# A change to a kernel

A Trainium2 kernel in raw Bass. Each change is traced through the code before it is run; then its result is given, and at the end why.

## The inputs

From the reference program:

~~~python
D_MODEL = 1024
BATCH = 1
SEQ = 256
DEPTH = 2
N_MEM = 256
HEAD_DIM = 64
EPS = 1e-6
MASK_VALUE = -1e9
LB_FLOOR = 1e-30
FOX_W = D_MODEL // 4
FOX_H = FOX_W // HEAD_DIM
FOX_BLOCK = 128
HG_W = D_MODEL // 4
HG_H = HG_W // HEAD_DIM
HG_K = HEAD_DIM
HG_V = HEAD_DIM
HG_CHUNK = 64
M2_W = D_MODEL // 2
M2_P = HEAD_DIM
M2_H = M2_W // M2_P
M2_G = 2
M2_N = 128
M2_CONV = 4
M2_CHUNK = 128
M2_CONV_CH = M2_W + 2 * M2_G * M2_N
D_MIX = FOX_W + HG_W + M2_W
IN_SPLITS = (FOX_W, FOX_W, FOX_W, FOX_H, HG_W, HG_W, HG_W, HG_W, M2_W, M2_CONV_CH, M2_H)
D_IN = 3 * FOX_W + FOX_H + 4 * HG_W + M2_W + M2_CONV_CH + M2_H
XA_H = 4
XA_D = D_MODEL // XA_H
D_FF = 128 * ((8 * D_MODEL // 3 + 127) // 128)
N_EXPERTS = 8
TOP_K = 2
MOE_BLOCK = 128
N_DENSE = (DEPTH + 1) // 2
N_MOE = DEPTH // 2
kernel_name = 'hybrid_fox_hgrn2_ssd_moe_trunk'
~~~

The reference program's inputs, by name, type and shape:

~~~text
x: float32 [1, 256, 1024]
mem: float32 [1, 256, 1024]
mix_norm_w: float32 [2, 1024]
w_in: float32 [2, 1024, 3340]
fox_f_bias: float32 [2, 4]
fox_norm_w: float32 [2, 256]
hg_lb_raw: float32 [2, 256]
hg_norm_w: float32 [2, 256]
m2_conv_w: float32 [2, 4, 1024]
m2_conv_b: float32 [2, 1024]
m2_dt_bias: float32 [2, 8]
m2_a_log: float32 [2, 8]
m2_d: float32 [2, 8]
m2_norm_w: float32 [2, 512]
w_out: float32 [2, 1024, 1024]
xa_norm_w: float32 [2, 1024]
xa_mem_norm_w: float32 [2, 1024]
xa_w_q: float32 [2, 1024, 1024]
xa_w_kv: float32 [2, 1024, 2048]
xa_w_o: float32 [2, 1024, 1024]
ffn_norm_w: float32 [2, 1024]
ffn_w1: float32 [1, 1024, 5632]
ffn_w2: float32 [1, 2816, 1024]
moe_router: float32 [1, 1024, 8]
moe_w1: float32 [1, 8, 1024, 5632]
moe_w2: float32 [1, 8, 2816, 1024]
final_norm_w: float32 [1024]
~~~

## The kernel

This version passes the check below. Parts that the changes do not touch are left out, as marked.

~~~python
from contextlib import ExitStack
import numpy as np
import concourse.bass as bass
from concourse import mybir
ALU = mybir.AluOpType
ACT = mybir.ActivationFunctionType
F32 = mybir.dt.float32
F32R = mybir.dt.float32r
U32 = mybir.dt.uint32
AX = mybir.AxisListType
P = 128
D = 1024
S = 256
NT = S // P
KT = D // P
DEPTH = 2
DFF = 2816
NF = DFF // P
NE = 8
DH = 64
FOX_H, HG_H, M2_H = 4, 4, 8
EPS = 1e-6
FLOOR = 1e-30
NEG = -1e30
LEVELS = (1, 2, 4, 8, 16, 32, 64)
CW = 2048
RING = 4
XRING = 6
HRING = 3
PASSES = 2
LIN = 17
LIN_CHUNKS = 2 * LIN
W1_CHUNKS = NF
W2_CHUNKS = NF // 2
FFN_CHUNKS = W1_CHUNKS + W2_CHUNKS
PROJ = (("hq_hf", "T"), ("gate_small", "R"), ("fq_fk", "T"), ("fv_hi", "R"), ("xbc0", "T"), ("xbc1", "T"),
# ... lines 37 to 43 stand in the diff
              ("fox_b", 4), ("dt_b", 8), ("a_log", 8), ("m2_d", 8))
PCOL = {}
_n = 0
for _l in range(DEPTH):
    for _name, _w in _PER_LAYER:
        PCOL[_name, _l] = (_n, _n + _w)
        _n += _w
for _name, _w in (("lb_raw", 4), ("router", KT * NE), ("final_w", D)):
    PCOL[_name] = (_n, _n + _w)
    _n += _w
NPAR = _n
CCOL = {}
_n = 0
for _name, _w in (("ident", P), ("neg", P), ("upto", P), ("ones", P), ("after", P), ("m2mask", 3 * P),
                  ("before", P), ("restart", 2 * S), ("iota", P), ("minus_half", 20)):
    CCOL[_name] = (_n, _n + _w)
    _n += _w
NCONST = _n
def constants():
    r = np.arange(P)
    upto = (r[:, None] <= r[None, :]).astype(np.float32)
    one = np.ones((P, P), np.float32)
    restart = np.broadcast_to((np.arange(2 * S) % 64 != 0).astype(np.float32), (P, 2 * S))
    parts = [np.eye(P, dtype=np.float32), (upto - np.eye(P)) * NEG, upto, one, (r[:, None] > r[None, :]) * 1.0,
             upto, one, upto, upto - np.eye(P), restart, np.broadcast_to(np.arange(P), (P, P)), np.full((P, 20), -0.5)]
    return np.concatenate([p.astype(np.float32) for p in parts], axis=1)
def level_masks():
    r = np.arange(P)
    masks = [r[:, None] == r[None, :]]
    for half in LEVELS:
        same = (r[:, None] // (2 * half)) == (r[None, :] // (2 * half))
        masks.append(same & ((r[:, None] // half) % 2 == 0) & ((r[None, :] // half) % 2 == 1))
    return np.stack(masks, axis=1).astype(np.uint32).reshape(P, -1)
def build(nc, x, mem, par, con, lvl, lin_w, ffn_w, out):
    groups = []
    for layer in range(DEPTH):
        groups += [(name, layer) for name, _ in PROJ]
# ... lines 81 to 87 left out
    def chunk0(layer, name=None):
        base = layer * (LIN_CHUNKS + FFN_CHUNKS)
        return base + (LIN_CHUNKS if name is None else 2 * PIDX[name])
    MOE0 = chunk0(1)
    with ExitStack() as ctx:
# ... lines 93 to 104 left out
        whi = sb("whi", [P, HRING, CW], F32R)
# ... lines 106 to 135 left out
        def par_(name, layer=None):
# ... lines 137 to 197 left out
        rsum = small_(8)
        rinv = small_(8)
        ssq = small_(20)
        rstd = small_(20)
# ... lines 202 to 301 left out
        def projected(eng, name, layer):
            eng.wait_ge(w_used, chunk0(layer, name) + 2)
# ... lines 304 to 309 left out
        def _(sp):
# ... lines 311 to 317 left out
            for layer in range(DEPTH):
                for c in range(LIN_CHUNKS):
                    load(chunk0(layer, PROJ[0][0]) + c, lin_w[layer * LIN_CHUNKS + c])
                if layer == 0:
                    for c in range(FFN_CHUNKS):
                        load(chunk0(0) + c, ffn_w[0, c])
            sp.wait_ge(w_used, chunk0(1, "xo0") + 1)
# ... lines 325 to 341 left out
        def _(pool):
# ... lines 343 to 346 left out
            for i, n in enumerate(order):
# ... lines 348 to 350 left out
                nc.gpsimd.tensor_tensor(rstd[:, 0:n], ssq[:, 0:n], const("minus_half")[:, 0:n],
                                        ALU.pow).then_inc(rs_ready, 1)
        @block.scalar
        def _(act):
            chain, split = [0], [0]
            def link(ins):
                chain[0] += 1
                ins.then_inc(act_c, 1)
                act.wait_ge(act_c, chain[0])
            def split_to(n):
                while split[0] <= min(n, MOE0 - 1):
                    m = split[0]
                    act.wait_ge(slot_loaded[m % RING], 16 * (m // RING + 1))
                    if m >= HRING:
                        act.wait_ge(w_used, m - HRING + 1)
                    nc.scalar.activation(whi[:, m % HRING, :], raw[:, m % RING, :], ACT.Copy).then_inc(hi_ready, 1)
                    split[0] += 1
            def after(name, layer):
                split_to(chunk0(layer, name) + 1 + HRING)
            split_to(HRING - 1)
# ... lines 371 to 380 left out
            def take(name, layer, *ops):
                after(name, layer)
                projected(act, name, layer)
                b = bank(name, layer)
                for dst, a, z, func, scale, one in ops:
                    src = pb[:, b:b + 2, a:z] if one is None else pb[:, b + one, a:z]
                    ins = nc.scalar.activation(dst, src, func, scale=scale)
                ins.then_inc(lin_act, 1)
            def cols(ap):
                return ap.rearrange("p a s -> p (a s)")
            def tiles(ap):
                return ap.rearrange("p (b a) s -> p b (a s)", b=2)
            act.wait_ge(lbx_ready, 1)
            nc.scalar.activation(lbe, lbe, ACT.Exp).then_inc(lbx_ready, 1)
            for layer in range(DEPTH):
                if layer:
                    act.wait_ge(ffn_added, 1)
                act.dma_start(memrows, mem.rearrange("b (t p) d -> p (b t) d", p=P)).then_inc(mem_in, 16)
                turn_out(norm_no(layer, "mix"), xTh, par_("mix_w", layer))
                take("hq_hf", layer, (cols(hqT), 0, 512, ACT.Silu, 1.0, 0), (cols(hfT), 0, 512, ACT.Copy, 1.0, 1))
                take("gate_small", layer, (gate, 0, 256, ACT.Silu, 1.0, None),
                     (raw12, 256, 268, ACT.Copy, 1.0, None))
                nc.scalar.preload_act_table_set("natural_log_exp_and_others")
                act.wait_ge(x12_ready, layer + 1)
                nc.scalar.activation(aexp, par_("a_log", layer), ACT.Exp)
                nc.scalar.activation(EX12, AX12, ACT.Exp, scale=-1.0).then_inc(e12_ready, 1)
                nc.scalar.activation(hr, cols(hfT), ACT.Exp, scale=-1.0).then_inc(hg_e, 1)
                take("fq_fk", layer, (cols(fqT), 0, 512, ACT.Copy, DH ** -0.5, 0),
                     (cols(fkT), 0, 512, ACT.Copy, 1.0, 1))
                turn_out(norm_no(layer, "mem"), memTh, par_("mem_w", layer))
                take("fv_hi", layer, (vtok, 0, 512, ACT.Copy, 1.0, None))
                act.wait_ge(hg_f, layer + 1)
                nc.scalar.activation(hl, hl, ACT.Ln).then_inc(hg_l, 1)
                act.wait_ge(fox_max, layer + 1)
                for hd in range(FOX_H):
                    for t in range(NT):
                        a, z = (0, P) if t == 0 else (P, 3 * P)
                        i = t * FOX_H + hd
# ... lines 419 to 425 stand in the diff
                        ins = nc.scalar.activation(
# ... lines 427 to 439 stand in the diff
                take("xk0", layer, (tiles(kX[:, 0:4, :]), 0, 512, ACT.Copy, 1.0, None))
                act.wait_ge(m2_t, layer + 1)
                nc.scalar.activation(xs, pb[:, 6:8, :], ACT.Copy).then_inc(m2_xs, 1)
# ... lines 443 to 449 stand in the diff
                after("out0", layer)
                after("out1", layer)
                take("xv1", layer, (vX[:, :, 512:1024], 0, 512, ACT.Copy, 1.0, None))
                turn_out(norm_no(layer, "xa"), xTh, par_("xa_w", layer))
                for i in range(2):
                    take(f"xq{i}", layer, (tiles(qX[:, 4 * i:4 * i + 4, :]), 0, 512, ACT.Copy, 256 ** -0.5, None))
                act.wait_ge(xa_max, layer + 1)
                for hd in range(4):
                    for t in range(NT):
                        i = 2 * hd + t
                        ins = nc.scalar.activation(Px[:, i, :], pb[:, 4 + hd, t * S:(t + 1) * S], ACT.Exp,
                                                   bias=nmax[:, i:i + 1], accum_out=rsum[:, i:i + 1])
                ins.then_inc(xa_p, 1)
                act.wait_ge(xa_pt, 2 * layer + 1)
                nc.scalar.activation(PTx[:, 0:2, :, :].rearrange("p h m s -> p h (m s)"), pb[:, 4:6, :],
                                     ACT.Copy).then_inc(xa_pta, 1)
                act.wait_ge(xa_o, layer + 1)
                nc.scalar.activation(xTh.rearrange("p (b a) s -> p b (a s)", a=2), pb[:, 4:8, :],
                                     ACT.Copy).then_inc(xa_oh, 1)
                after("xo1", layer)
                turn_out(norm_no(layer, "ffn"), xTh, par_("ffn_w", layer))
                if layer == 0:
                    for j in range(NF // 2):
                        split_to(chunk0(0) + 2 * j + 1 + HRING)
                        act.wait_ge(w_used, chunk0(0) + 2 * j + 2)
                        b = 2 * (j % 2)
                        nc.scalar.activation(silu[:, j % 2, :, :], pb[:, b:b + 2, 0:S], ACT.Silu).then_inc(silu_ready, 1)
                        act.wait_ge(g_ready, j + 1)
                        nc.scalar.activation(hTh[:, 2 * j:2 * j + 2, :], gated[:, j % 2, :, :],
                                             ACT.Copy).then_inc(hT_hi, 1)
                    split_to(chunk0(0) + FFN_CHUNKS - 1 + HRING)
            act.wait_ge(rt_d, 1)
            nc.scalar.activation(ge, gd, ACT.Exp).then_inc(rt_e, 1)
            def experts(p):
                def gathered_hi(expert, e):
                    act.wait_ge(gathered, expert + 1)
# ... lines 486 to 498 left out
                with act.Fori(0, NE // 2) as pair:
                    for e in range(2):
# ... lines 501 to 503 left out
                        def split_experts(m):
                            while done[0] <= m:
# ... lines 506 to 509 left out
                                act.wait_ge(w_used, at - HRING + 1)
                                nc.scalar.activation(whi[:, (MOE0 + c) % HRING, :], xraw_slots[c % XRING],
                                                     ACT.Copy).then_inc(hi_ready, 1)
                                done[0] += 1
                        split_experts(HRING - 1)
                        outputs_hi(expert)
                        for j in range(NF // 2):
                            split_experts(2 * j + 1 + HRING)
# ... lines 518 to 525 left out
                        split_experts(W1_CHUNKS + HRING)
# ... lines 527 to 541 left out
        def _(pe):
            ident = const("ident")
            upto, after, before, ones = const("upto"), const("after"), const("before"), const("ones")
# ... lines 545 to 561 left out
            def parts(n):
                return whi[:, n % HRING, :], wlo[:, n % RING, :]
            def project(name, layer, act_in, chunks=(0, 1)):
                g = GI[name, layer]
                prev = groups[g - 2]
                if 0 in chunks and g >= 2 and prev[0] != "w1":
                    pe.wait_ge(lin_dve if by_dve(prev) else lin_act, evac_count(prev))
                b = bank(name, layer)
                for c in chunks:
                    n = chunk0(layer, name) + c
                    pe.wait_ge(lo_ready, n + 1)
                    if PROJ[PIDX[name]][1] == "T":
                        w = [part.rearrange("p (k m) -> p k m", k=KT) for part in parts(n)]
                        for i in range(2):
                            for k in range(KT):
                                mm = split_product(pb[:, b + c, i * S:(i + 1) * S],
                                                   [part[:, k, i * P:(i + 1) * P] for part in w],
                                                   [part[:, k, :] for part in act_in], k == 0, k == KT - 1)
                    else:
                        w = [part.rearrange("p (k m) -> p k m", k=KT // 2) for part in parts(n)]
                        for t in range(NT):
                            for kk in range(KT // 2):
                                k = c * (KT // 2) + kk
                                mm = split_product(pb[:, b + t, :], [part[:, k, t * P:(t + 1) * P] for part in act_in],
                                                   [part[:, kk, :] for part in w], k == 0, k == KT - 1)
                    mm.then_inc(w_used, 1)
            X, M = (xTh, xTl), (memTh, memTl)
            for layer in range(DEPTH):
                turn(norm_no(layer, "mix"))
                pe.wait_ge(xT_lo, norm_no(layer, "mix") + 1)
                project("hq_hf", layer, X)
                project("gate_small", layer, X)
                project("fq_fk", layer, X)
                turn(norm_no(layer, "mem"))
                project("fv_hi", layer, X)
                pe.wait_ge(lin_act, evac_count(("fv_hi", layer)))
                pe.wait_ge(fa_ready, layer + 1)
                pe.wait_ge(xT_lo, norm_no(layer, "mem") + 1)
                for hd in range(FOX_H):
                    r = slice(DH * (hd % 2), DH * (hd % 2) + DH)
                    q, k = fqT[r, hd // 2, :], fkT[r, hd // 2, :]
                    b = pb[:, 4 + hd, :]
                    nc.tensor.matmul(b[:, 0:P], q[:, 0:P], k[:, 0:P], start=True, stop=False)
                    nc.tensor.matmul(b[:, 0:P], AUf[:, 0, hd, :], after, start=False, stop=False)
                    nc.tensor.matmul(b[:, 0:P], ident, const("neg"), start=False, stop=True)
                    nc.tensor.matmul(b[:, P:3 * P], q[:, P:S], k, start=True, stop=False)
                    nc.tensor.matmul(b[:, P:3 * P], AUf[:, 1, hd, :], ones_after, start=False, stop=False)
# ... lines 609 to 615 stand in the diff
                        n = 3 * hd + i
# ... lines 617 to 622 stand in the diff
                    v = vtok[:, :, hd * DH:(hd + 1) * DH]
                    o = pb[:, 7, :].rearrange("p (t h d) -> p t h d", t=NT, h=FOX_H)
                    nc.tensor.matmul(o[:, 0, hd, :], PTf[:, hd, 0, :], v[:, 0, :], start=True, stop=True)
                    nc.tensor.matmul(o[:, 1, hd, :], PTf[:, hd, 1, :], v[:, 0, :], start=True, stop=False)
                    mm = nc.tensor.matmul(o[:, 1, hd, :], PTf[:, hd, 2, :], v[:, 1, :], start=False, stop=True)
                mm.then_inc(fox_o, 1)
                project("xbc1", layer, X, (1,))
                pe.wait_ge(fox_ok, layer + 1)
                NL = len(LEVELS) + 2
                for lv in range(NL):
                    n = layer * NL + lv
                    pe.wait_ge(hg_qk, n + 1)
                    if n >= 2:
                        pe.wait_ge(hg_sel, n - 1)
                    Q = (hqT.rearrange("p a s -> p (a s)") if lv == 0 else Ql[:, lv % 2, :])
                    K = (hk if lv == 0 else Kl[:, lv % 2, :])
                    b = 4 + 2 * (lv % 2)
                    for hd in range(HG_H):
                        r = slice(DH * (hd % 2), DH * (hd % 2) + DH)
                        o = S * (hd // 2)
                        if lv < NL - 1:
                            for t in range(NT):
                                i = 2 * (hd // 2) + t
                                mm = nc.tensor.matmul(pb[:, b + hd % 2, i * P:(i + 1) * P],
                                                      K[r, o + t * P:o + (t + 1) * P], Q[r, o + t * P:o + (t + 1) * P],
                                                      start=True, stop=True)
                        else:
                            i = hd // 2
# ... lines 651 to 660 stand in the diff
                    at = 4 * (hd % 2) + 2 * (hd // 2)
                    o = pb[:, 7, :].rearrange("p (t h d) -> p t h d", t=NT, h=HG_H)
                    nc.tensor.matmul(o[:, 0, hd, :], ScT[:, at, :], v[:, 0, :], start=True, stop=True)
# ... lines 664 to 669 stand in the diff
                    B, C = xcv[:, 4 + g, :], xcv[:, 6 + g, :]
                    nc.tensor.matmul(pb[:, 4 + g, 0:S], B[:, 0:P], C, start=True, stop=True)
                    nc.tensor.matmul(pb[:, 4 + g, S:S + P], B[:, P:S], C[:, P:S], start=True, stop=True)
                for t in range(NT):
                    for c in range(4):
                        mm = nc.tensor.transpose(pb[:, 6 + t, c * P:(c + 1) * P], xcv[:, c, t * P:(t + 1) * P], ident)
                mm.then_inc(m2_t, 1)
                pe.wait_ge(m2_a, layer + 1)
                pe.wait_ge(m2_cb, layer + 1)
# ... lines 679 to 684 stand in the diff
                        b = pb[:, 4 + i, :]
                        nc.tensor.matmul(b[:, 0:2 * P], ALm[:, 0, hd, :], upto_ones, start=True, stop=False)
# ... lines 687 to 693 stand in the diff
                    o = slice(hd * DH, (hd + 1) * DH)
                    nc.tensor.matmul(pb[:, 4, o], Mm[:, hd, 0:P], xh[:, 0, :], start=True, stop=True)
# ... lines 696 to 702 stand in the diff
                project("out0", layer, X)
                project("out1", layer, X)
                project("xv1", layer, M)
                turn(norm_no(layer, "xa"))
                pe.wait_ge(xT_lo, norm_no(layer, "xa") + 1)
                project("xq0", layer, X)
                project("xq1", layer, X)
                pe.wait_ge(lin_act, evac_count(("xq1", layer)))
                for hd in range(4):
                    for t in range(NT):
                        for k in range(2):
                            mm = nc.tensor.matmul(pb[:, 4 + hd, t * S:(t + 1) * S],
                                                  qX[:, 2 * hd + k, t * P:(t + 1) * P], kX[:, 2 * hd + k, :],
                                                  start=(k == 0), stop=(k == 1))
                mm.then_inc(xa_lg, 1)
                pe.wait_ge(xa_pn, layer + 1)
                for hd in range(4):
                    for m in range(2):
                        for t in range(NT):
                            mm = nc.tensor.transpose(pb[:, 4 + hd, m * S + t * P:m * S + (t + 1) * P],
                                                     Px[:, 2 * hd + t, m * P:(m + 1) * P], ident)
                    if hd % 2:
                        mm.then_inc(xa_pt, 1)
                pe.wait_ge(xa_pta, layer + 1)
                pe.wait_ge(xa_ptd, layer + 1)
                for hd in range(4):
                    for k in range(2):
                        for m in range(2):
                            c = hd * 256 + k * P
                            mm = nc.tensor.matmul(pb[:, 4 + hd, k * S:(k + 1) * S], vX[:, m, c:c + P],
                                                  PTx[:, hd, m, :], start=(m == 0), stop=(m == 1))
                mm.then_inc(xa_o, 1)
                pe.wait_ge(xa_ol, layer + 1)
                project("xo0", layer, X)
                project("xo1", layer, X)
                turn(norm_no(layer, "ffn"))
                pe.wait_ge(xT_lo, norm_no(layer, "ffn") + 1)
                if layer == 0:
                    pe.wait_ge(lin_dve, evac_count(("xo1", 0)))
                    for j in range(NF // 2):
# ... lines 743 to 745 left out
                        for i in range(2):
                            n = chunk0(0) + 2 * j + i
                            pe.wait_ge(lo_ready, n + 1)
                            w = [part.rearrange("p (k m) -> p k m", k=KT) for part in parts(n)]
                            for half in range(2):
                                for k in range(KT):
                                    mm = split_product(pb[:, b + i, half * S:(half + 1) * S],
                                                       [part[:, k, half * P:(half + 1) * P] for part in w],
                                                       [part[:, k, :] for part in X], k == 0, k == KT - 1)
                            mm.then_inc(w_used, 1)
                    for c in range(W2_CHUNKS):
                        n = chunk0(0) + W1_CHUNKS + c
# ... lines 758 to 785 left out
            def experts(p):
# ... lines 787 to 811 left out
                with pe.Fori(0, NE // 2) as pair:
                    for e in range(2):
# ... lines 814 to 821 left out
                        def ready(c):
                            pe.wait_ge(lo_ready, expert * FFN_CHUNKS + (MOE0 + c + 1))
                            n = MOE0 + e * FFN_CHUNKS + c
                            return whi[:, n % HRING, :], xlo_slots[(n - MOE0) % XRING]
# ... lines 826 to 875 left out
        def _(dve):
            chain, split = [0], [0]
            V = nc.vector
            def link(ins):
                chain[0] += 1
                ins.then_inc(dve_c, 1)
                dve.wait_ge(dve_c, chain[0])
            def split_to(n):
                while split[0] <= min(n, MOE0 - 1):
                    m = split[0]
                    dve.wait_ge(hi_ready, m + 1)
                    V.tensor_tensor(wlo[:, m % RING, :], raw[:, m % RING, :], whi[:, m % HRING, :].bitcast(F32),
                                    ALU.subtract).then_inc(lo_ready, 1)
                    split[0] += 1
            def after(name, layer):
                split_to(chunk0(layer, name) + 1 + HRING)
# ... lines 892 to 895 left out
            def rstd_of(src, scratch):
                for t in range(NT):
                    ins = V.scalar_tensor_tensor(out=scratch[:, t, :], in0=src[:, t, :], scalar=1.0 / D,
                                                 in1=src[:, t, :], op0=ALU.mult, op1=ALU.mult,
                                                 accum_out=ssq[:, t:t + 1])
                link(ins)
                V.tensor_scalar(ssq[:, 0:NT], ssq[:, 0:NT], EPS, None, ALU.add).then_inc(ss_ready, 1)
                root(NT)
            def normalise(src, scratch):
                rstd_of(src, scratch)
                for t in range(NT):
                    ins = V.tensor_scalar(xn[:, t, :], src[:, t, :], rstd[:, t:t + 1], None, ALU.mult)
# ... lines 908 to 919 left out
            def add_rows(name, layer, half):
                after(name, layer)
# ... lines 922 to 925 left out
            split_to(HRING - 1)
# ... lines 927 to 934 left out
            link(V.reciprocal(lb_s, lb_s))
# ... lines 936 to 943 left out
            for layer in range(DEPTH):
# ... lines 945 to 951 left out
                after("gate_small", layer)
# ... lines 953 to 961 left out
                def convolve(half):
                    after(f"xbc{half}", layer)
                    dve.wait_ge(lin_act, evac_count((f"xbc{half}", layer)))
                    for tap in (3, 2, 1, 0):
                        for c in range(4 * half, 4 * half + 4):
                            if tap == 3:
                                ins = V.tensor_scalar(xcv[:, c, :], xraw[:, c, 3:3 + S], cw[:, 4 * c + 3:4 * c + 4],
                                                      cb[:, c:c + 1], ALU.mult, ALU.add)
                            else:
                                dve.wait_ge(dve_c, chain[0] - 3)
                                ins = V.scalar_tensor_tensor(out=xcv[:, c, :], in0=xraw[:, c, tap:tap + S],
                                                             scalar=cw[:, 4 * c + tap:4 * c + tap + 1],
                                                             in1=xcv[:, c, :], op0=ALU.mult, op1=ALU.add)
                            chain[0] += 1
                            if half == 1 and tap == 0 and c == 7:
                                chain[0] -= 1
                                ins.then_inc(conv_ready, 1)
                            else:
                                ins.then_inc(dve_c, 1)
                dve.wait_ge(e12_ready, layer + 1)
                link(V.tensor_scalar(Z12, EX12, 2.0, None, ALU.add))
                link(V.reciprocal(Z12, Z12))
# ... lines 984 to 987 left out
                    link(V.scalar_tensor_tensor(out=PO12, in0=PO12, scalar=1.0 / d, in1=ZZ12, op0=ALU.add, op1=ALU.mult))
                link(V.scalar_tensor_tensor(out=PO12, in0=PO12, scalar=1.0, in1=Z12, op0=ALU.add, op1=ALU.mult))
                link(V.tensor_scalar(X12, X12, 0.0, None, ALU.max))
                link(V.scalar_tensor_tensor(out=SP12, in0=PO12, scalar=2.0, in1=X12, op0=ALU.mult, op1=ALU.add))
                for t in range(NT):
                    V.tensor_scalar(A12[:, t, 0:4], SP12[:, t, 0:4], -1.0, None, ALU.mult)
                    ins = V.scalar_tensor_tensor(out=A12[:, t, 4:12], in0=SP12[:, t, 4:12], scalar=-1.0, in1=aexp,
                                                 op0=ALU.mult, op1=ALU.mult)
                link(ins)
                for t in range(NT):
                    V.tensor_tensor(AUf[:, t, :, :], const("upto").unsqueeze(1).to_broadcast([P, FOX_H, P]),
                                    bc(A12[:, t, 0:4], P), ALU.mult)
                V.tensor_copy(ABf, bc(A12[:, 0, 0:4], P)).then_inc(fa_ready, 1)
                after("fq_fk", layer)
                turn_out(norm_no(layer, "mem"), memTh, memTl, par_("mem_w", layer))
                dve.wait_ge(hg_e, layer + 1)
                link(V.tensor_scalar(he, hr, 1e37, None, ALU.min))
                link(V.tensor_scalar(hr, he, 1.0, None, ALU.add))
                link(V.reciprocal(hr, hr))
                for a in range(2):
                    i = 2 * layer + a
                    c = slice(a * S, (a + 1) * S)
                    V.scalar_tensor_tensor(out=hk[:, c], in0=he[:, c], scalar=lb1m[:, i:i + 1], in1=hr[:, c],
                                           op0=ALU.mult, op1=ALU.mult)
                    ins = V.tensor_scalar(hl[:, c], hr[:, c], lb1m[:, i:i + 1], lbfl[:, i:i + 1], ALU.mult, ALU.add)
                link(ins)
                link(V.tensor_scalar(hc, hl, 2.0 ** -40, 2.0 ** 60, ALU.is_lt, ALU.mult))
                V.scalar_tensor_tensor(out=hl, in0=hc, scalar=1.0, in1=hl, op0=ALU.max,
                                       op1=ALU.mult).then_inc(hg_f, 1)
                hq = hqT.rearrange("p a s -> p (a s)")
                V.tensor_scalar(hq, hq, DH ** -0.5, None, ALU.mult)
                V.memset(ScT, 0.0).then_inc(hg_qk, 1)
                after("fv_hi", layer)
                dve.wait_ge(fox_lg, layer + 1)
                V.tensor_reduce(nmax[:, 0:4], pb[:, 4:8, 0:P], AX.X, ALU.max, negate=True)
                V.tensor_reduce(nmax[:, 4:8], pb[:, 4:8, P:3 * P], AX.X, ALU.max, negate=True).then_inc(fox_max, 1)
                dve.wait_ge(hg_l, layer + 1)
# ... lines 1025 to 1036 stand in the diff
                                rinv.rearrange("p (t h) -> p t h", t=NT).unsqueeze(3).to_broadcast([P, NT, FOX_H, DH]),
                                ALU.mult).then_inc(fox_ok, 1)
                NL = len(LEVELS) + 2
                def exponents(lv):
                    n = layer * (NL - 1) + lv - 1
                    if lv >= 3:
                        dve.wait_ge(hg_x, n - 1)
                    if lv < NL - 1:
                        half = LEVELS[lv - 1]
                        c = hc.rearrange("p (b x i) -> p b x i", x=2, i=half)
                        d = Dl[:, (lv - 1) % 2, :].rearrange("p (b x i) -> p b x i", x=2, i=half)
                        nb = 2 * S // (2 * half)
                        mid = c[:, :, 0, half - 1:half].to_broadcast([P, nb, half])
                        V.tensor_tensor(d[:, :, 0, :], mid, c[:, :, 0, :], ALU.subtract)
                        if half == 64:
                            ins = V.tensor_copy(d[:, :, 1, :], c[:, :, 1, :])
                        else:
                            ins = V.tensor_tensor(d[:, :, 1, :], c[:, :, 1, :], mid, ALU.subtract)
                        ins.then_inc(hg_d, 1)
                        return
                    e = Dl[:, (lv - 1) % 2, :].rearrange("p (a t i) -> p a t i", a=2, t=NT)
                    c = hc.rearrange("p (a t i) -> p a t i", a=2, t=NT)
                    mid, end = ([c[:, :, 0, i:i + 1].to_broadcast([P, 2, 64]) for i in (63, 127)])
                    V.tensor_tensor(e[:, :, 0, 0:64], mid, c[:, :, 0, 0:64], ALU.subtract)
                    V.tensor_tensor(e[:, :, 0, 64:P], end, c[:, :, 0, 64:P], ALU.subtract)
                    V.tensor_copy(e[:, :, 1, 0:64], c[:, :, 1, 0:64])
                    link(V.tensor_tensor(e[:, :, 1, 64:P], c[:, :, 1, 64:P],
                                         c[:, :, 1, 63:64].to_broadcast([P, 2, 64]), ALU.add))
                    V.tensor_tensor(e[:, :, 0, 0:64], e[:, :, 0, 0:64], end, ALU.add).then_inc(hg_d, 1)
                def operands(lv):
                    dve.wait_ge(hg_x, layer * (NL - 1) + lv)
                    if lv >= 3:
                        dve.wait_ge(hg_s, layer * NL + lv - 1)
                    V.tensor_tensor(Ql[:, lv % 2, :], hq, El[:, (lv - 1) % 2, :], ALU.mult)
                    V.tensor_tensor(Kl[:, lv % 2, :], hk, El[:, (lv - 1) % 2, :], ALU.mult).then_inc(hg_qk, 1)
                def select(lv):
                    n = layer * NL + lv
                    dve.wait_ge(hg_s, n + 1)
                    b = 4 + 2 * (lv % 2)
                    if lv == NL - 1:
                        V.tensor_copy(ScO.rearrange("p (b h) q -> p b (h q)", b=2),
                                      pb[:, b:b + 2, 0:2 * P]).then_inc(hg_sel, 1)
                    else:
                        if n:
                            dve.wait_ge(hg_sel, n)
                        V.copy_predicated(ScT, lmask[:, lv, :].unsqueeze(1).to_broadcast([P, 8, P]),
# ... lines 1083 to 1095 stand in the diff
                for t in range(NT):
# ... lines 1097 to 1105 stand in the diff
                dve.wait_ge(m2_xs, layer + 1)
                for t in range(NT):
                    heads = xs[:, t, :].rearrange("p (h d) -> p h d", d=DH)
                    V.tensor_tensor(xcd[:, t, :].rearrange("p (h d) -> p h d", d=DH), heads, bc(SP12[:, t, 4:12], DH),
                                    ALU.mult)
                    V.tensor_tensor(ytmp[:, t, :].rearrange("p (h d) -> p h d", d=DH), heads,
                                    bc(par_("m2_d", layer), DH), ALU.mult)
                dve.wait_ge(m2_cb, layer + 1)
                for rnd in range(2):
                    dve.wait_ge(m2_e, 2 * layer + rnd + 1)
                    m = Mm[:, 4 * rnd:4 * rnd + 4, :]
                    V.tensor_tensor(m, m, CBs[:, rnd, :].unsqueeze(1).to_broadcast([P, 4, 3 * P]),
                                    ALU.mult).then_inc(m2_m, 1)
                split_to(chunk0(layer, "xk1") + HRING)
                dve.wait_ge(m2_y, layer + 1)
                om = xn[:, :, 512:1024]
                link(V.tensor_tensor(om, ytmp, pb[:, 4:6, :], ALU.add))
                link(V.tensor_tensor(om, om, zs, ALU.mult))
                link(V.tensor_tensor(sq, xn, xn, ALU.mult))
                ss = ssq.rearrange("p (t c) -> p t c", c=10)
                V.tensor_reduce(ss[:, :, 0:8], sq[:, :, 0:512].rearrange("p t (h d) -> p t h d", d=DH), AX.X, ALU.add)
                link(V.tensor_reduce(ss[:, :, 8:10], sq[:, :, 512:1024].rearrange("p t (h d) -> p t h d", d=256),
                                     AX.X, ALU.add))
                V.tensor_scalar(ss[:, :, 0:8], ss[:, :, 0:8], 1.0 / DH, EPS, ALU.mult, ALU.add)
                V.tensor_scalar(ss[:, :, 8:10], ss[:, :, 8:10], 1.0 / 256, EPS, ALU.mult, ALU.add).then_inc(ss_ready, 1)
                after("xk1", layer)
                root(20)
                rs = rstd.rearrange("p (t c) -> p t c", c=10)
                for t in range(NT):
                    a = xn[:, t, 0:512].rearrange("p (h d) -> p h d", d=DH)
                    V.tensor_tensor(a, a, bc(rs[:, t, 0:8], DH), ALU.mult)
                    a = xn[:, t, 512:1024].rearrange("p (h d) -> p h d", d=256)
                    ins = V.tensor_tensor(a, a, bc(rs[:, t, 8:10], 256), ALU.mult)
                link(ins)
                V.tensor_tensor(xn[:, :, 256:512], xn[:, :, 256:512], gate, ALU.mult).then_inc(xn_ready, 1)
                after("xv0", layer)
                turn_out(norm_no(layer, "mixed"), xTh, xTl, par_("out_w", layer))
# ... lines 1143 to 1146 left out
                after("xv1", layer)
                turn_out(norm_no(layer, "xa"), xTh, xTl, par_("xa_w", layer))
                after("xq1", layer)
                dve.wait_ge(xa_lg, layer + 1)
                V.tensor_reduce(nmax, pb[:, 4:8, :].rearrange("p b (t m) -> p (b t) m", t=NT), AX.X, ALU.max,
                                negate=True).then_inc(xa_max, 1)
                dve.wait_ge(xa_p, layer + 1)
                link(V.reciprocal(rinv, rsum))
                V.tensor_tensor(Px, Px, bc(rinv, S), ALU.mult).then_inc(xa_pn, 1)
# ... lines 1156 to 1166 left out
                if layer == 0:
                    for j in range(NF // 2):
                        split_to(chunk0(0) + 2 * j + 1 + HRING)
# ... lines 1170 to 1177 left out
                    split_to(chunk0(0) + FFN_CHUNKS - 1 + HRING)
                    dve.wait_ge(w_used, chunk0(0) + FFN_CHUNKS)
# ... lines 1180 to 1201 left out
            link(V.reciprocal(g12[:, 0, :], gs))
# ... lines 1203 to 1213 left out
            link(V.tensor_reduce(most, pb[:, 5, 2 * NE:3 * NE], AX.X, ALU.max))
            V.tensor_scalar(over_flag.bitcast(U32), most, float(P), None, ALU.is_gt).then_inc(routed_ok, 1)
            dve.wait_ge(routed_ok, 1)
            def experts(p):
# ... lines 1218 to 1246 left out
                with dve.Fori(0, NE // 2) as pair:
                    for e in range(2):
# ... lines 1249 to 1251 left out
                        def split_experts(m):
                            while done[0] <= m:
                                c = e * FFN_CHUNKS + done[0]
                                dve.wait_ge(hi_ready, pair * (2 * FFN_CHUNKS) + (moe_chunk(p) + c + 1))
                                V.tensor_tensor(xlo_slots[c % XRING], xraw_slots[c % XRING], whi[:, (MOE0 + c) % HRING, :].bitcast(F32),
# ... lines 1257 to 1264 left out
                        split_experts(HRING - 1)
                        outputs_lo(lag)
                        for j in range(NF // 2):
                            split_experts(2 * j + 1 + HRING)
# ... lines 1269 to 1282 left out
                        split_experts(W1_CHUNKS + HRING)
# ... lines 1284 to 1295 left out
            for t in range(NT):
                ins = V.scalar_tensor_tensor(out=xn[:, t, :], in0=h[:, t, :], scalar=rstd[:, t:t + 1],
                                             in1=par_("final_w"), op0=ALU.mult, op1=ALU.mult)
            ins.then_inc(fin_ready, 1)
def kernel(**inputs):
# ... lines 1301 to 1323 left out
    for l in range(DEPTH):
        w_in = a["w_in"][l]
        cut = np.cumsum([0, 256, 256, 256, FOX_H, 256, 256, 256, 256, 512, 1024, M2_H])
        fq, fk, fv, ff, hq, hf, hi, hg, z, xbc, dt = (w_in[:, i:j] for i, j in zip(cut[:-1], cut[1:]))
        pad = np.zeros((D, 512 - 256 - FOX_H - M2_H), w_in.dtype)
        w = {"hq_hf": np.concatenate([hq, hf], 1), "gate_small": np.concatenate([hg, ff, dt, pad], 1),
             "xbc0": xbc[:, :512], "xbc1": xbc[:, 512:], "fq_fk": np.concatenate([fq, fk], 1),
# ... lines 1331 to 1360 left out
~~~

## The check

Each version is built for the chip and then run in the instruction-level simulator with its race detector on. The run must end, and the outputs must be finite and agree with the reference within bounds. A version can fail by a data race, a semaphore race, a deadlock, NaN or inf, wrong values, a read of memory that it has not written, or a refusal by the build. The simulator fills memory that was never written with NaN and refuses most reads of bytes that still belong to an earlier tile.

## Change 1, to the kernel above

~~~diff
--- before.py
+++ after.py
@@ -37,7 +37,6 @@
         ("z", "R"), ("xk0", "T"), ("xk1", "T"), ("xv0", "R"), ("out0", "R"), ("out1", "R"), ("xv1", "R"),
         ("xq0", "T"), ("xq1", "T"), ("xo0", "R"), ("xo1", "R"))
 PIDX = {name: i for i, (name, _) in enumerate(PROJ)}
-FILL = {3: 0, 5: 1, 7: 2}
 DVE_EVAC = ("out0", "out1", "xo0", "xo1")
 assert len(PROJ) == LIN
 _PER_LAYER = (("mix_w", 8), ("xa_w", 8), ("mem_w", 8), ("ffn_w", 8), ("out_w", 8), ("conv_w", 32), ("conv_b", 8),
@@ -419,7 +418,7 @@
                         ins = nc.scalar.activation(Pf[:, hd, a:z], pb[:, 4 + hd, a:z], ACT.Exp,
                                                    bias=nmax[:, i:i + 1], accum_out=rsum[:, i:i + 1])
                 ins.then_inc(fox_p, 1)
-                for i in range(2):
+                def take_xbc(i):
                     after(f"xbc{i}", layer)
                     projected(act, f"xbc{i}", layer)
                     for b in range(2):
@@ -427,13 +426,17 @@
                             xraw[:, 4 * i + 2 * b:4 * i + 2 * b + 2, 3:],
                             pb[:, bank(f"xbc{i}", layer) + b, :].rearrange("p (a s) -> p a s", a=2), ACT.Copy)
                     ins.then_inc(lin_act, 1)
+                take_xbc(0)
+                split_to(chunk0(layer, "xbc1") + HRING)
                 NL = len(LEVELS) + 2
                 for lv in range(1, NL):
-                    if lv in FILL:
-                        split_to(chunk0(layer, "z") + FILL[lv] + HRING)
                     act.wait_ge(hg_d, layer * (NL - 1) + lv)
                     act.wait_ge(hg_qk, layer * NL + max(1, lv - 1))
                     nc.scalar.activation(El[:, (lv - 1) % 2, :], Dl[:, (lv - 1) % 2, :], ACT.Exp).then_inc(hg_x, 1)
+                    if lv == 2:
+                        take_xbc(1)
+                    if lv in (6, 8):
+                        split_to(chunk0(layer, "z") + (lv - 6) // 2 + HRING)
                 act.wait_ge(conv_ready, layer + 1)
                 nc.scalar.activation(xcv, xcv, ACT.Silu).then_inc(xcv_ready, 1)
                 take("z", layer, (zs, 0, 512, ACT.Silu, 1.0, None))
@@ -443,7 +446,8 @@
                 for r in range(2):
                     act.wait_ge(m2_seg, 2 * layer + r + 1)
                     nc.scalar.activation(Mm[:, 4 * r:4 * r + 4, :], pb[:, 4:8, 0:3 * P], ACT.Exp).then_inc(m2_e, 1)
-                split_to(chunk0(layer, "xk1") + HRING)
+                    if r == 1:
+                        split_to(chunk0(layer, "xk1") + HRING)
                 take("xk1", layer, (tiles(kX[:, 4:8, :]), 0, 512, ACT.Copy, 1.0, None))
                 take("xv0", layer, (vX[:, :, 0:512], 0, 512, ACT.Copy, 1.0, None))
                 turn_out(norm_no(layer, "mixed"), xTh, par_("out_w", layer))
@@ -609,7 +613,7 @@
                     nc.tensor.matmul(b[:, P:2 * P], ABf[:, hd, :], after, start=False, stop=False)
                     mm = nc.tensor.matmul(b[:, 2 * P:3 * P], ident, const("neg"), start=False, stop=True)
                 mm.then_inc(fox_lg, 1)
-                project("xbc0", layer, X)
+                project("xbc0", layer, X, (0,))
                 pe.wait_ge(fox_p, layer + 1)
                 for hd in range(FOX_H):
                     for i in range(3):
@@ -617,6 +621,7 @@
                         mm = nc.tensor.transpose(pb[:, 4 + n // 4, (n % 4) * P:(n % 4 + 1) * P],
                                                  Pf[:, hd, i * P:(i + 1) * P], ident)
                 mm.then_inc(fox_pt, 1)
+                project("xbc0", layer, X, (1,))
                 project("xbc1", layer, X, (0,))
                 pe.wait_ge(fox_ptc, layer + 1)
                 for hd in range(FOX_H):
@@ -651,10 +656,9 @@
                             mm = nc.tensor.matmul(pb[:, b + hd % 2, i * P:(i + 1) * P], K[r, o:o + P],
                                                   Q[r, o + P:o + 2 * P], start=True, stop=True)
                     mm.then_inc(hg_s, 1)
-                    if lv + 2 in FILL:
-                        c = FILL[lv + 2]
-                        project(("z", "xk0")[c // 2], layer, (X, M)[c // 2], (c % 2,))
-                project("xk0", layer, M, (1,))
+                    if lv in (1, 3):
+                        project("z", layer, X, ((lv - 1) // 2,))
+                project("xk0", layer, M, (0,))
                 pe.wait_ge(hg_sel, (layer + 1) * NL)
                 for hd in range(HG_H):
                     v = vtok[:, :, 256 + hd * DH:256 + (hd + 1) * DH]
@@ -664,6 +668,7 @@
                     nc.tensor.matmul(o[:, 1, hd, :], ScO[:, at // 2, :], v[:, 0, :], start=True, stop=False)
                     mm = nc.tensor.matmul(o[:, 1, hd, :], ScT[:, at + 1, :], v[:, 1, :], start=False, stop=True)
                 mm.then_inc(hg_o, 1)
+                project("xk0", layer, M, (1,))
                 pe.wait_ge(xcv_ready, layer + 1)
                 pe.wait_ge(hg_ok, layer + 1)
                 for g in range(2):
@@ -679,6 +684,7 @@
                 pe.wait_ge(m2_xs, layer + 1)
                 for rnd in range(2):
                     if rnd:
+                        project("xk1", layer, M, (0,))
                         pe.wait_ge(m2_e, 2 * layer + 1)
                     for i in range(4):
                         hd = 4 * rnd + i
@@ -687,7 +693,7 @@
                         nc.tensor.matmul(b[:, P:2 * P], ABm[:, hd, :], upto, start=False, stop=True)
                         mm = nc.tensor.matmul(b[:, 2 * P:3 * P], ALm[:, 1, hd, :], upto, start=True, stop=True)
                     mm.then_inc(m2_seg, 1)
-                project("xk1", layer, M, (0,))
+                project("xk1", layer, M, (1,))
                 pe.wait_ge(m2_m, 2 * layer + 2)
                 for hd in range(M2_H):
                     xh = xcd[:, :, hd * DH:(hd + 1) * DH]
@@ -696,7 +702,6 @@
                     nc.tensor.matmul(pb[:, 5, o], Mm[:, hd, P:2 * P], xh[:, 0, :], start=True, stop=False)
                     mm = nc.tensor.matmul(pb[:, 5, o], Mm[:, hd, 2 * P:3 * P], xh[:, 1, :], start=False, stop=True)
                 mm.then_inc(m2_y, 1)
-                project("xk1", layer, M, (1,))
                 project("xv0", layer, M)
                 turn(norm_no(layer, "mixed"))
                 pe.wait_ge(xT_lo, norm_no(layer, "mixed") + 1)
@@ -1025,12 +1030,12 @@
                 link(V.scalar_tensor_tensor(out=hl, in0=hc, scalar=-60.0 * float(np.log(2.0)) / 2.0 ** 60, in1=hl,
                                             op0=ALU.mult, op1=ALU.add))
                 link(V.tensor_tensor_scan(hc, const("restart"), hl, 0.0, ALU.mult, ALU.add))
-                convolve(0)
                 dve.wait_ge(fox_pt, layer + 1)
                 V.tensor_copy(PTf.rearrange("p h i q -> p (h i q)"),
                               pb[:, 4:7, :].rearrange("p b q -> p (b q)")).then_inc(fox_ptc, 1)
+                link(V.reciprocal(rinv, rsum))
+                convolve(0)
                 split_to(chunk0(layer, "xbc1") + HRING)
-                link(V.reciprocal(rinv, rsum))
                 dve.wait_ge(fox_o, layer + 1)
                 V.tensor_tensor(xn[:, :, 0:256].rearrange("p t (h d) -> p t h d", d=DH),
                                 pb[:, 7, :].rearrange("p (t h d) -> p t h d", t=NT, h=FOX_H),
@@ -1083,13 +1088,14 @@
                                           pb[:, b:b + 2, :].rearrange("p b (i q) -> p (b i) q", q=P)
                                           ).then_inc(hg_sel, 1)
                 exponents(1)
-                convolve(1)
                 for lv in range(1, NL):
-                    if lv in FILL:
-                        split_to(chunk0(layer, "z") + FILL[lv] + HRING)
                     if lv + 1 < NL:
                         exponents(lv + 1)
                     operands(lv)
+                    if lv == 3:
+                        convolve(1)
+                    if lv in (5, 7):
+                        split_to(chunk0(layer, "z") + (lv - 5) // 2 + HRING)
                     select(lv - 1)
                 select(NL - 1)
                 V.tensor_copy(ABm, bc(A12[:, 1, 4:12], P))
@@ -1097,9 +1103,12 @@
                     ins = V.tensor_tensor(ALm[:, t, :, :], const("after").unsqueeze(1).to_broadcast([P, M2_H, P]),
                                           bc(A12[:, t, 4:12], P), ALU.mult)
                 ins.then_inc(m2_a, 1)
-                after("xk0", layer)
+                split_to(chunk0(layer, "xk0") + HRING)
                 dve.wait_ge(hg_o, layer + 1)
                 V.tensor_copy(xn[:, :, 256:512], pb[:, 7, :].rearrange("p (t c) -> p t c", t=NT)).then_inc(hg_ok, 1)
+                ss = ssq.rearrange("p (t c) -> p t c", c=10)
+                rs = rstd.rearrange("p (t c) -> p t c", c=10)
+                after("xk0", layer)
                 dve.wait_ge(m2_t, layer + 1)
                 V.tensor_tensor(CBs, pb[:, 4:6, 0:3 * P], const("m2mask").unsqueeze(1).to_broadcast([P, 2, 3 * P]),
                                 ALU.mult).then_inc(m2_cb, 1)
~~~

### Trace

1. Hunks in order.
 - FILL is deleted.
 - ACT: the xbc evacuation becomes `take_xbc(i)`. `take_xbc(0)` and a split to xbc1+3 precede the level loop, `take_xbc(1)` follows lv 2, and splits follow lv 6 and 8. Touches xraw, lin_act, hi_ready.
 - ACT: the xk1 split moves inside `for r`, at r==1.
 - PE: xbc0 is divided around the fox transposes. z chunks go after lv 1 and 3, xk0 c0 after the loop, xk0 c1 after hg_o, xk1 c0 before the m2_e wait, xk1 c1 before the m2_m wait.
 - DVE: the PTf copy and `reciprocal(rinv, rsum)` precede `convolve(0)`. `convolve(1)` moves behind `operands(3)`, with splits after lv 5 and 7. The xk0 split is cut into +3 and then `after`. `ss` and `rs` are bound earlier.

2. Numbering within a layer, two chunks per name: fv_hi 6,7; xbc0 8,9; xbc1 10,11; z 12,13; xk0 14,15; xk1 16,17; xv0 18,19. ACT splitting m needs `w_used >= m - 2`, so chunk m-3 must be used. DVE needs `hi_ready >= m + 1`, and PE needs `lo_ready >= n + 1`. `after` reaches chunk0+4. The SP body with its refill wait is left out. If it waits for the low part of m-4, that is checked in step 7.

3. Does the fox section lock up? `after("fv_hi")` splits through 10 on ACT and DVE, needing only chunk 7. PE runs 8, then waits fox_p. ACT gives fox_p before `take_xbc(0)`. PE transposes into banks 4 to 6, raises fox_pt, then runs 9 and 10, whose low parts exist. `take_xbc(0)` splits 11 and 12, needing chunks 8 and 9, and waits w_used 10. ACT's split to 13 needs chunk 10. DVE now waits fox_pt first, which depends on none of its later splits, and gives fox_ptc. `convolve(0)` splits through 12 and waits for the xbc0 evacuation, then DVE splits 13. PE's chunk 11 needs lo_ready 12, which `convolve(0)` supplies. Had `convolve(0)` stayed before fox_pt, it would still have found chunk 9 behind only fox_p and the transposes, so the new order removes a wait.

4. Is rsum complete when `reciprocal` reads it earlier? The exps write it, the last one raises fox_p, PE waits for that, and its transposes raise fox_pt, on which DVE waits. The `link` waits for the reciprocal to finish before the multiply reads rinv. The fox output writes bank 7. Its old scores were read by DVE before fox_max and by ACT before fox_p, so PE's wait on fox_p covers both.

5. Level loop, layer 0 counts, first trips. `exponents(1)` and `exponents(2)` give hg_d 2. ACT lv 1 needs hg_d 1 and hg_qk 1; lv 2 needs hg_d 2 and hg_qk 1. `take_xbc(1)` then splits 14, needing chunk 11, which PE ran before fox_ok. DVE lv 1 gets hg_x 1, raises hg_qk to 2, and select(0) takes hg_s 1. PE lv 1 raises hg_s 2, then runs z chunk 12 with lo_ready 13 present from `convolve(0)`. Its bank wait is the xbc0 evacuation, already made.
 At lv 3 DVE does `exponents(4)` on hg_x 2 and `operands(3)` on hg_x 3. That hg_x 3 comes after `take_xbc(1)`, which needs nothing from DVE beyond lo_ready 12. `convolve(1)` needs hi 15 and the xbc1 evacuation, both earlier on ACT. PE lv 3 needs hg_qk 4, then runs chunk 13 with lo_ready 14.

6. Do the late splits wait on each other? ACT lv 6 needs hg_d 6, from `exponents(6)` in DVE's lv 5, and hg_qk 5, from `operands(4)`. Its split to 15 needs chunk 12. DVE's split to 15 follows `operands(5)`, so both ACT inputs are already out. At the last pair ACT lv 8 needs hg_d 8 (DVE lv 7) and hg_qk 7 (`operands(6)`), then splits 16 on chunk 13. DVE's split to 16 follows `operands(7)`, fed by hg_x 7. PE gave chunks 12 and 13 at lv 1 and 3, before the selects concerned. `operands(8)` finds hg_x 8, raised before ACT's split. No cycle.

7. Refill, under the step 2 reading: ACT's 13 needs low part 9 and 14 needs 10, both from fv_hi. 15 and 16 need 11 and 12, from `convolve(0)`. 17 and 18 need 13 and 14. 19 and 20 need 15 and 16. All are done before ACT reaches them.

8. After the loop PE's xk0 chunk 14 needs lo_ready 15 (`convolve(1)`) and the xbc1 evacuation. hg_sel 9 frees banks 4 to 7 and hg_o follows. Chunk 15 needs lo_ready 16, from DVE lv 5. ACT: conv_ready, Silu, z taken on w_used 14, then `take("xk0")` splits 17 on chunk 14 and 18 on chunk 15. DVE's split to 17 therefore passes before hg_o is needed, hg_ok is raised, and `after("xk0")` needs only chunk 15, which PE runs before waiting hg_ok. The split in two matters only for timing. m2_t then comes, and m2_cb, m2_xs follow.

9. In the m2 rounds PE's chunk 16 needs lo_ready 17 (DVE lv 7) and the z evacuation. ACT r=0 exp needs only m2_seg 1. At r=1 m2_e is raised before the split to 19, which needs chunk 16. Chunk 17 has lo_ready 18. DVE splits 19 after m2_m, and xv0's chunks 18 and 19 get theirs without m2_y, since DVE's split to 19 stands before its m2_y wait. `take("xk1")` splits 20 on chunk 17.

10. Convolution hazards. Inside `convolve(1)` each tap after tap 3 waits `chain[0] - 3`: entering tap 2, chain is base+4 and the wait is base+1, exactly the same c at tap 3. The last op swaps dve_c for conv_ready and takes its count back, so a later link in `exponents(8)` waits a reachable number. Both halves precede conv_ready on the DVE queue, which the Trainium skill's PSUM page calls strict FIFO, and ACT's in-place Silu waits for it. xraw's next rewrite follows that conv_ready.

11. PSUM and accumulation. The `g - 2` wait gives alternating bank pairs, though `bank` itself is left out. "T" chunks fill separate banks. z, type "R", accumulates its two chunks across lv 2 and 3, whose scores are in banks 4 to 7, so no start flag in z's banks intervenes. Every c=0 call waits for the evacuation two groups back. M's low half was awaited before fox, and X is not rewritten until the xa and mixed norms' later turns.

12. Names: `ins` is local to `take_xbc`, `ss` and `rs` are views without instructions, and no printed use of FILL remains. whi slot m%3 and wlo slot m%4 stay covered by the w_used wait through hi_ready.

13. No fault is found. The riskiest new access is the xbc1 evacuation inside ACT's loop with `convolve(1)` between operands(3) and select(2). `projected` (w_used 12) and the lin_act wait close it, and chunk 11 runs before PE enters the levels. The forecast is a pass; remaining doubt lies in the omitted SP and `bank` lines.

Verdict before the run: it passes the check (chance of passing: 92 in 100).

### Result

The version passed the check.

## Why change 1 passed

A near version deadlocked:

~~~text
DeadlockException: Deadlock detected!
simulate(): machine quiescent with 26 timeline(s) still parked — deadlock:
  core 0 I-10697: parked on SemWait { wait: SyncWait { sync_type: semaphore, id: 104, ant_name: Some("hi_ready"), wait_mode: sem_ge_imm, wait_value: Some(14), wait_reg: None }, receive_overhead_ns: 7 }
  core 0 I-1372: parked on SemWait { wait: SyncWait { sync_type: semaphore, id: 115, ant_name: Some("ss_ready"), wait_mode: sem_ge_imm, wait_value: Some(3), wait_reg: None }, receive_overhead_ns: 35 }
[cut]
~~~

From that version to this one:

~~~diff
--- before.py
+++ after.py
@@ -428,4 +428,5 @@
                     ins.then_inc(lin_act, 1)
                 take_xbc(0)
+                split_to(chunk0(layer, "xbc1") + HRING)
                 NL = len(LEVELS) + 2
                 for lv in range(1, NL):
~~~

The tightest point is the chunk split between the fox section and the level loop. In layer 0, `take_xbc(0)` calls `after("xbc0")`, which splits chunks up to 12 and leaves `hi_ready` at 13. On the vector queue, `split_to(chunk0(layer, "xbc1") + HRING)` splits chunk 13 and so waits for `hi_ready` 14. That wait stands before `fox_ok` and before `exponents(1)`, the first to raise `hg_d`.

The scalar queue's own `split_to(chunk0(layer, "xbc1") + HRING)`, right after `take_xbc(0)`, supplies the 14. It needs `w_used` 11. The tensor queue reaches that with xbc1's first chunk, before it needs anything from this vector split.

The near version lacks exactly that line. Its scalar queue goes on to `act.wait_ge(hg_d, layer * (NL - 1) + lv)`, while the vector queue waits for the fourteenth high part. The next scalar split, inside `take_xbc(1)`, lies beyond that wait. The message shows `hi_ready` parked at 14, likely the vector instruction. The parked `ss_ready` wait for 3 is likely the Pool queue downstream. The scalar wait on `hg_d` is in the cut part, so it is inferred.

The rule comes from the code: in-order queues must not each wait for what the other issues later.

The trace in hindsight. The forecast was right. Step 3 decided it: it places "ACT's split to 13" on chunk 10 and the vector split after it, both before the levels. It did not say that this scalar line is what keeps `hg_d` and `hi_ready` from closing a cycle, and step 13 named the xbc1 evacuation as the riskiest place instead.

Step 11 is false in "Every c=0 call waits for the evacuation two groups back": the code waits only if `g >= 2 and prev[0] != "w1"`, so layer 0's first two groups do not. The calls this change moves do wait.

Step 7 rests on a guess about the left-out SP body, and step 11 partly on the unprinted `bank`. The pass settles both doubts for the simulator only; a chip run is not run.

To carry over. When weight splits move between in-order queues that feed each other, compute the highest `hi_ready` that the consumer's split needs before its next signal, and check that the producer issues that split before it waits for that signal.
